# A change to a kernel

A Trainium2 kernel in Tile. Each change is traced through the code before it is run; then its result is given, and at the end why.

## The inputs

From the reference program:

~~~python
D_MODEL = 2048
BATCH = 1
SEQ = 512
DEPTH = 1
D_HGRN = D_MODEL // 2
HGRN_HEAD_DIM = 128
HGRN_HEADS = D_HGRN // HGRN_HEAD_DIM
D_POOL = D_MODEL - D_HGRN
POOL_WINDOWS = (2, 4, 8, 16)
POOL_GROUPS = len(POOL_WINDOWS)
POOL_GROUP_DIM = D_POOL // POOL_GROUPS
D_MIX = D_HGRN + D_POOL
D_IN = 4 * D_HGRN + D_POOL
D_FF = ((8 * D_MODEL // 3 + 255) // 256) * 256
CONV_WIDTH = 3
CHUNK = 64
N_MOD = 6
EPS = 1e-6
kernel_name = 'hymba_style_hgrn2_pool_hybrid'
_drawn_inputs = setup_inputs
def setup_inputs(seed: int = 0):
    key = jax.random.key(seed)
    ks = jax.random.split(key, 17)
    f32 = jnp.float32
    def nrm(k, shape, scale):
        return jax.random.normal(k, shape, f32) * scale
    def gain(k, shape):
        return 1.0 + 0.02 * jax.random.normal(k, shape, f32)
    return {
        'x': nrm(ks[0], (BATCH, SEQ, D_MODEL), 1.0),
        'c': nrm(ks[1], (BATCH, D_MODEL), 1.0),
        'ada_w': nrm(ks[2], (DEPTH, D_MODEL, N_MOD * D_MODEL), 0.5 * D_MODEL ** -0.5),
        'ada_b': nrm(ks[3], (DEPTH, N_MOD * D_MODEL), 0.01),
        'mix_norm_g': gain(ks[4], (DEPTH, D_MODEL)),
        'w_in': nrm(ks[5], (DEPTH, D_MODEL, D_IN), D_MODEL ** -0.5),
        'hgrn_lower_bounds': nrm(ks[6], (DEPTH, D_HGRN), 0.1),
        'hgrn_norm_g': gain(ks[7], (DEPTH, HGRN_HEAD_DIM)),
        'pool_w': nrm(ks[8], (DEPTH, POOL_GROUPS, POOL_GROUP_DIM, POOL_GROUP_DIM), POOL_GROUP_DIM ** -0.5),
        'pool_scale': gain(ks[9], (DEPTH, D_POOL)),
        'w_out': nrm(ks[10], (DEPTH, D_MIX, D_MODEL), D_MIX ** -0.5),
        'ffn_norm_g': gain(ks[11], (DEPTH, D_MODEL)),
        'w_up': nrm(ks[12], (DEPTH, D_MODEL, 2 * D_FF), D_MODEL ** -0.5),
        'conv_w': nrm(ks[13], (DEPTH, CONV_WIDTH, D_FF), CONV_WIDTH ** -0.5),
        'conv_b': nrm(ks[14], (DEPTH, D_FF), 0.01),
        'w_down': nrm(ks[15], (DEPTH, D_FF, D_MODEL), D_FF ** -0.5),
        'final_norm_g': gain(ks[16], (D_MODEL,)),
    }
def setup_inputs(seed=0):
    import zlib
    import numpy as np
    out = dict(_drawn_inputs(seed))
    spreads = {}
    factors = {'ada_b': 4.686,
     'mix_norm_g': 8.0,
     'hgrn_norm_g': 28.116,
     'pool_scale': 24.282,
     'ffn_norm_g': 23.299,
     'conv_b': 64.0,
     'final_norm_g': 8.374}
    for name, (base, spread) in spreads.items():
        noise = np.random.default_rng([zlib.crc32(name.encode()), seed]).standard_normal(out[name].shape)
        drawn = base * np.exp(spread * noise) if base else spread * noise
        out[name] = jnp.asarray(drawn.astype(out[name].dtype))
    for name, factor in factors.items():
        out[name] = (out[name] * factor).astype(out[name].dtype)
    return out
~~~

## The kernel

This version passes the check below. Parts that the changes do not touch are left out, as marked.

~~~python
from contextlib import ExitStack
from functools import partial
import concourse.bass as bass
import concourse.tile as tile
from concourse import mybir
from concourse._compat import with_exitstack
F32 = mybir.dt.float32
F32R = mybir.dt.float32r
U8 = mybir.dt.uint8
AF = mybir.ActivationFunctionType
ALU = mybir.AluOpType
P = 128
T = 512
KT = 16
# ... lines 15 to 22 stand in the diff
U = 1024
BORD = list(range(16))
C_G1, C_AB, C_G2, C_FG = 0, 16, 112, 128
# ... lines 26 to 45 stand in the diff
        return pm.tile([P, T], F32, tag="mm", name="mm")
    def sm_ps():
        return ph.tile([P, T], F32, tag="sm", name="sm")
    cs = cp.tile([P, C_N], F32, name="cs")
    mk = cp.tile([P, len(MASKED) * 256], U8, name="mk")
    ident = cs[:, C_ID:C_ID + P]
    eps = cp.tile([P, 1], F32, name="eps")
    V.memset(eps, EPS)
    ones_m = cp.tile([P, P], F32, name="ones_m")
    V.memset(ones_m, 1.0 / (P * KT))
    ones_h = cp.tile([P, P], F32, name="ones_h")
    V.memset(ones_h, 1.0 / (P * P))
    ca = [rp.tile([P, U], F32, tag="raw", name="ca") for _ in range(2)]
    for i in range(2):
        nc.sync.dma_start(ca[i], c[:, i * U:(i + 1) * U].partition_broadcast(P))
    for i in range(2):
        A.activation(ca[i], ca[i], AF.Silu)
    lbt = cp.tile([P, NH], F32, name="lbt")
    oml = cp.tile([P, NH], F32, name="oml")
    lp = cp.tile([P, NH], F32, name="lp")
    lr = cp.tile([P, NH], F32, name="lr")
    lraw = cs[:, C_LB:C_LB + NH]
    def exp_ln_table():
        tc.keep_in_program_order(A.preload_act_table_set("natural_log_exp_and_others"))
    exp_ln_table()
    mods = [cp.tile([P, KT], F32, name=f"mod{i}") for i in range(6)]
    def gemv(src, vec):
        a = sp.tile([P, 2], F32, tag="acc", bufs=4, name="acc")
        for i in range(2):
            r = rp.tile([P, U], F32, tag="raw", name="raw")
            nc.sync.dma_start(r, src[:, i * U:(i + 1) * U])
            V.scalar_tensor_tensor(out=r, in0=r, scalar=1.0, in1=vec[i], op0=ALU.mult, op1=ALU.mult,
                                   accum_out=a[:, i:i + 1])
        return a
    def ada_tile(m, k):
        a = gemv(ada[m * KT + k], ca)
        if (m, k) == (1, 0):
            nc.sync.dma_start(cs, cst)
# ... lines 84 to 116 stand in the diff
        E.matmul(o, wL, mH, start=False, stop=stop)
    def rstd_of(ps, n=T):
        r = tt(n=n)
        A.activation(r, ps, AF.Ln, bias=eps)
# ... lines 121 to 127 stand in the diff
        V.scalar_tensor_tensor(out=l, in0=src, scalar=sc, in1=h.bitcast(F32), op0=ALU.mult, op1=ALU.subtract)
        return h, l
    def split_shifted(src, sh):
        h, l = hl_tiles()
        A.activation(h, src, AF.Identity, bias=sh)
        V.scalar_tensor_tensor(out=l, in0=src, scalar=sh, in1=h.bitcast(F32), op0=ALU.add, op1=ALU.subtract)
        return h, l
    def split(src, pool=False):
        h, l = hl_tiles()
        A.copy(h, src)
        (G if pool else V).tensor_tensor(l, src, h.bitcast(F32), op=ALU.subtract)
        return h, l
    def sumsq(ssa, k, t, eng):
        if k == 0:
            A.activation(ssa, t, AF.Square)
        else:
            s = tt(n=t.shape[-1])
# ... lines 145 to 162 stand in the diff
    ssa = tt()
    a1 = cp.tile([P, KT], F32, name="a1")
    for k in range(KT):
        ada_tile(1, k)
        xt = tt()
        nc.sync.dma_start(xt, x[k])
        V.scalar_tensor_tensor(out=a1[:, k:k + 1], in0=mods[1][:, k:k + 1], scalar=1.0, in1=cs[:, C_G1 + k:C_G1 + k + 1],
                               op0=ALU.add, op1=ALU.mult)
        sumsq(ssa, k, xt, V)
        xs.append(xt)
        hs.append(split_scaled(xt, a1[:, k:k + 1]))
        for f in range(8):
            if f % 4 == 0:
# ... lines 176 to 182 stand in the diff
        G.tensor_copy(mk[:, i * 256:(i + 1) * 256].rearrange("p (n c) -> p n c", n=NCH),
                      mf[:, i * 64:(i + 1) * 64].unsqueeze(1).broadcast_to([P, NCH, 64]))
    V.tensor_tensor(lp, lraw, lraw, op=ALU.subtract)
    A.activation(lp, lp, AF.Exp)
    V.reciprocal(lr, lp)
    V.tensor_tensor(lp, lp, lr, op=ALU.mult)
    V.tensor_tensor(lbt, lp, lp, op=ALU.subtract)
    V.tensor_scalar(lbt, lbt, 0.0, 1.0, ALU.max, ALU.min)
    V.tensor_scalar(oml, lbt, -1.0, 1.0, ALU.mult, ALU.add)
    raw_z = {}
    for f in range(8):
        z = tt()
        if f == 0:
            A.copy(z, accs[0])
            nps = mm_ps()
            E.matmul(nps, ones_m, ssa, start=True, stop=True)
            rb0 = rstd_of(nps)
            V.tensor_tensor(z, z, rb0, op=ALU.mult)
        else:
# ... lines 202 to 208 stand in the diff
    biases = cp.tile([P, KT + 4], F32, name="biases")
    ngs = cp.tile([P, 1], F32, name="ngs")
    V.tensor_scalar(ngs, cs[:, C_NG:C_NG + 1], float(P) ** -0.5, None, ALU.mult)
    def log_sig(z):
        a = tt()
        A.activation(a, z, AF.Abs)
        A.activation(a, a, AF.Exp, scale=-1.0)
        A.activation(a, a, AF.Ln, bias=1.0)
        V.scalar_tensor_tensor(out=a, in0=z, scalar=0.0, in1=a, op0=ALU.min, op1=ALU.subtract)
        return a
    def silu_batch(items):
        for z, b in items:
            tc.keep_in_program_order(A.activation(z, z, AF.Silu, bias=b))
        exp_ln_table()
    def bias_col(f):
        b = BORD.index(f)
        return biases[:, b:b + 1]
    def biased(f):
        z = raw_z.pop(f)
        if f < KT:
            V.tensor_scalar(z, z, bias_col(f), None, ALU.add)
# ... lines 230 to 232 left out
    def have(hd, f):
        i = zi(hd, f)
        return nbias[0] > BORD.index(i) if i < KT else i in raw_z
    def fin_q(hd):
        if hd % 2 == 0:
            items = []
            for i in range(2):
                f = zi(hd + i, 0)
                qs[hd + i] = raw_z.pop(f)
                items.append((qs[hd + i], bias_col(f) if f < KT else 0.0))
            silu_batch(items)
        A.activation(qs[hd], qs[hd], AF.Copy, scale=oml[:, hd:hd + 1])
    def fin_f(hd):
        z = biased(zi(hd, 1))
        m = log_sig(z)
        r = tt()
        V.tensor_tensor(r, m, z, op=ALU.subtract)
        kk = tt()
        A.activation(kk, r, AF.Exp)
        A.activation(z, z, AF.Exp, scale=-1.0)
        A.activation(z, z, AF.Ln, scale=lbt[:, hd:hd + 1], bias=1.0)
        V.tensor_tensor(m, m, z, op=ALU.add)
# ... lines 255 to 257 left out
    def hgrn(hd):
        while not (have(hd, 1) and (hd % 2 or have(hd + 1, 0))):
            yield False
        fin_q(hd)
        yield False
# ... lines 263 to 266 left out
        X = {}
# ... lines 268 to 296 left out
        def lev_pe(li):
# ... lines 298 to 300 left out
            for n in range(NCH):
# ... lines 302 to 304 left out
                else:
                    for b in range(64 // h):
                        r0 = b * 2 * h
                        c0 = n * 64 + b * h
                        E.matmul(s[r0:r0 + h, c0:c0 + h], kt_[:, n * P + r0:n * P + r0 + h], qe[:, c0:c0 + h],
                                 start=True, stop=True)
        def lev_cp(li):
# ... lines 312 to 315 left out
            else:
                w = 2 * h
                for b in range(P // w):
                    src = s[b * w:b * w + h, :256].rearrange("p (n b h) -> p n b h", n=NCH, h=h)[:, :, b, :]
                    A.copy(chunks(sc[b * w:b * w + h])[:, :, b * w + h:b * w + w], src)
        def fin_vec():
            ce = chunks(c_)
            X["el"] = el = sp.tile([P, NCH], F32, tag="el", bufs=4, name="el")
# ... lines 324 to 328 left out
        def kt_pe():
            kd = X.pop("kd")
            X["kp"] = kp = sm_ps()
            for n in range(NCH - 1):
                E.transpose(kp[:, sls[n]], kd[:, sls[n]], ident)
        def kt_cp():
            X["kT"] = kT = tt()
            A.copy(kT[:, :3 * P], X.pop("kp")[:, :3 * P])
        def s_pe():
            kT, v = X.pop("kT"), vs[hd // 4]
            X["dS"] = dS = sm_ps()
            for n in range(NCH - 1):
                E.matmul(dS[:, sls[n]], kT[:, sls[n]], v[n][:, f0:f0 + P], start=True, stop=True)
        def s_cp():
            dS, el = X.pop("dS"), X.pop("el")
            X["S"] = S = tt()
            A.copy(S[:, sls[0]], dS[:, sls[0]])
            for n in range(1, NCH - 1):
                V.scalar_tensor_tensor(out=S[:, sls[n]], in0=S[:, sls[n - 1]], scalar=el[:, n:n + 1], in1=dS[:, sls[n]],
                                       op0=ALU.mult, op1=ALU.add)
        def o_pe():
            S, sc, v = X.pop("S"), X.pop("sc"), vs[hd // 4]
            X["o"] = o = sm_ps()
            for n in range(NCH):
                E.matmul(o[:, sls[n]], v[n][:, f0:f0 + P], sc[:, sls[n]], start=True, stop=n == 0)
                if n:
                    E.matmul(o[:, sls[n]], S[:, sls[n - 1]], q[:, sls[n]], start=False, stop=True)
        def o_cp():
            o = X.pop("o")
            X["sq"] = sq = tt()
            A.activation(sq, o, AF.Square)
            X["y"] = y = tt()
            A.activation(y, o, AF.Copy, scale=ngs)
        def n_pe():
            X["n"] = nrm = sm_ps()
            E.matmul(nrm, ones_h, X.pop("sq"), start=True, stop=True)
        def n_cp():
            y = X.pop("y")
            V.tensor_tensor(y, y, rstd_of(X.pop("n")), op=ALU.mult)
            ys[hd] = y
        def nop():
            pass
        stages = [(nop, diag_pe, diag_cp)]
        stages += [(partial(lev_vec, i), partial(lev_pe, i), partial(lev_cp, i)) for i in range(len(LEVELS))]
        stages += [(fin_vec, kt_pe, kt_cp)]
        for a, b in ((s_pe, s_cp), (o_pe, o_cp), (n_pe, n_cp)):
            stages += [(nop, nop, nop)] * 2 + [(nop, a, b)]
        for i in range(len(stages) + 4):
            while i == 2 + len(LEVELS) + 4 and hd // 4 not in vs:
                yield True
            if i >= 4:
                stages[i - 4][2]()
            if 2 <= i < len(stages) + 2:
                stages[i - 2][1]()
            if i < len(stages):
                stages[i][0]()
            yield i > len(LEVELS)
# ... lines 386 to 408 stand in the diff
        pooled[ui] = (h, l)
        yield
    POOLW = (2, 4, 8, 16)
    def pool_all():
        for gi in range(4):
            for k in range(2):
                while nbias[0] <= BORD.index(8 + 2 * gi + k):
                    yield
                yield from fin_u(2 * gi + k)
            r = rp.tile([P, U], F32, tag="raw", name="raw")
            nc.sync.dma_start(r[:, :T], pool_w[gi])
            h, l = tt(F32R), tt(F32R)
            A.copy(h, r[:, :T])
            V.tensor_tensor(l, r[:, :T], h.bitcast(F32), op=ALU.subtract)
            yield
            yield
            os = []
            for e in range(2):
                o = mm_ps()
                for k in range(2):
                    sl = slice(k * 256 + e * P, k * 256 + (e + 1) * P)
                    mm3(o, h[:, sl], l[:, sl], *pooled[2 * gi + k], k == 0, k == 1)
                os.append(o)
            yield
            for e in range(2):
                y = tt()
                i = 2 * gi + e
                A.activation(y, os[e], AF.Copy, scale=cs[:, C_PS + i:C_PS + i + 1])
                ys[NH + i] = y
            yield
    bg = []
    nbias = [0]
    def pump(n=1):
        for _ in range(n):
            i = 0
            while i < len(bg):
                r = next(bg[i], None)
                if r is None:
                    bg.pop(i)
                elif r:
# ... lines 449 to 452 left out
    def pump_pool():
        while pq:
            try:
                next(pq[0])
                break
            except StopIteration:
                pq.pop(0)
    def bcast_vec(m):
        ps = sm_ps()
        E.transpose(ps[:KT, :P], m, ident)
# ... lines 463 to 469 left out
            r = rp.tile([P, U], F32, tag="raw", name="sb")
# ... lines 471 to 481 left out
    def std_tile(srcs, o, side=None):
        n = len(srcs)
        for k in range(n):
            if k % 4 == 0:
                wH, wL = st.get()
            sl = slice((k % 4) * P, (k % 4 + 1) * P)
            mm3(o, wH[:, sl], wL[:, sl], srcs[k][0], srcs[k][1], k == 0, k == n - 1)
            if side is not None and k % 4 == 3:
                side()
    adaq = [(0, k) for k in range(KT)]
# ... lines 492 to 500 left out
    def ada_next():
        if adaq:
            ada_tile(*adaq.pop(0))
# ... lines 504 to 518 left out
        std_tile(hs, o, side=sd if f < 15 else resplit1)
        z = tt()
        V.tensor_tensor(z, o, rb0, op=ALU.mult)
        raw_z[f] = z
    hs = hs_new
# ... lines 524 to 527 left out
    def proj_i(g, side):
        o = [mm_ps() for _ in range(3)] + [sm_ps()]
        for k in range(KT):
            wH, wL = st.get()
# ... lines 532 to 547 left out
    for f in range(8, 16):
        o = mm_ps()
        std_tile(hs, o, side=sd)
        z = tt()
        A.copy(z, o)
        raw_z[f + 8] = z
        if f % 2:
            bg.append(hgrn(f // 2))
    proj_i(1, mk_side(pumps=0.75, adas=0.5, pools=0.5))
    for _ in bgen:
# ... lines 558 to 560 left out
    for hd in range(8):
        o = mm_ps()
        std_tile(hs, o, side=sd)
        t = tt()
        A.copy(t, o)
        gs.append(t)
    while pq:
        pump_pool()
    x1 = []
    hs = [split(ys.pop(k)) for k in range(NH, 2 * NH)]
# ... lines 571 to 573 left out
    def gate_y():
        for hd in range(8):
            if hd in ys and gs[hd] is not None:
                V.tensor_tensor(ys[hd], ys[hd], gs[hd], op=ALU.mult)
                gs[hd] = None
    for f in range(KT):
        xr = tt()
        nc.sync.dma_start(xr, x[f])
        o = mm_ps()
        std_tile(hs, o, side=sd)
        V.scalar_tensor_tensor(out=xr, in0=o, scalar=mods[2][:, f:f + 1], in1=xr, op0=ALU.mult, op1=ALU.add)
        x1.append(xr)
# ... lines 586 to 589 left out
    while bg:
        pump()
        gate_y()
    hs = [split(ys.pop(k)) for k in range(NH)]
    while len(adaq) > 2 * KT:
        ada_next()
    a2 = cp.tile([P, KT], F32, name="a2")
    V.scalar_tensor_tensor(out=a2, in0=mods[4], scalar=1.0, in1=cs[:, C_G2:C_G2 + KT], op0=ALU.add, op1=ALU.mult)
    h2 = []
    def scaled(k):
        h2.append(split_scaled(x1[k], a2[:, k:k + 1]))
    sd = mk_side(adas=0.5)
    ssa = tt()
    for f in range(KT):
        o = mm_ps()
        std_tile(hs, o, side=sd)
        V.scalar_tensor_tensor(out=x1[f], in0=o, scalar=mods[2][:, f:f + 1], in1=x1[f], op0=ALU.mult, op1=ALU.add)
# ... lines 607 to 632 stand in the diff
        w0, w1, w2 = (cs[:, C_CW + i * NJ + j:C_CW + i * NJ + j + 1] for i in range(3))
        A.activation(t, a, AF.Identity, scale=w2, bias=cs[:, C_CB + j:C_CB + j + 1])
        V.scalar_tensor_tensor(out=t[:, 1:], in0=a[:, :T - 1], scalar=w1, in1=t[:, 1:], op0=ALU.mult, op1=ALU.add)
# ... lines 636 to 669 stand in the diff
        a = gemv(w_qft[KT + i], vec2[0])
        V.tensor_tensor(biases[:, KT + i:KT + i + 1], a[:, 0:1], a[:, 1:2], op=ALU.add)
# ... lines 672 to 735 stand in the diff
        return np.ascontiguousarray(a)
    def cols(v):
        return v.reshape(-1, P).T
    x = ac(inputs["x"][0].T).reshape(KT, P, T)
    ada = ac(inputs["ada_w"][0].T).reshape(96, P, KT * P)
    def std(w):
        k, f = w.shape
        w = w.reshape(2, k // 2 // P, P, f // P, P).transpose(3, 0, 2, 1, 4)
        return ac(w).reshape(2 * (f // P), P, U)
    w = inputs["w_in"][0]
    seg = [w[:, i * 1024:(i + 1) * 1024] for i in range(5)]
    qf = np.stack([seg[0].reshape(2048, NH, P), seg[1].reshape(2048, NH, P)], axis=2)
    first = qf[:, :4].reshape(KT, P, U)
    second = std(qf[:, 4:].reshape(2048, U))
    wi = ac(seg[2].reshape(8, 2, P, 2, 512).transpose(3, 0, 2, 1, 4)).reshape(16, P, U)
    u = seg[4]
    w_in = np.concatenate([first, std(u), wi[:8], second, wi[8:], std(seg[3])], axis=0)
    qfu = np.concatenate([qf[:, :4].reshape(2048, 8, P), u.reshape(2048, 8, P)], axis=1)[:, BORD]
    up0 = np.stack([inputs["w_up"][0][:, (h * NJ + j) * P:(h * NJ + j + 1) * P] for j in range(2) for h in range(2)], axis=1)
    w_qft = ac(np.concatenate([qfu, up0], axis=1).transpose(1, 2, 0))
# ... lines 756 to 763 stand in the diff
        cols(inputs["mix_norm_g"][0]), cols(inputs["ada_b"][0]), cols(inputs["ffn_norm_g"][0]),
        cols(inputs["final_norm_g"]), cols(inputs["hgrn_lower_bounds"][0]), cols(inputs["hgrn_norm_g"][0]),
        cols(inputs["pool_scale"][0]), cols(cw[0]), cols(cw[1]), cols(cw[2]), cols(inputs["conv_b"][0]),
        np.eye(P, dtype=np.float32), np.broadcast_to((1.0 / (t + 1)).astype(np.float32), (P, 16)),
    ], axis=1)
    s = np.arange(P)[:, None]
    ms = []
    for h in MASKED:
        j = np.arange(64)[None, :]
# ... lines 773 to 786 stand in the diff
        args.append(nc.dram_tensor(f"in_{i}_dram", a.shape, _mybir.dt.from_np(a.dtype), kind="ExternalInput").ap())
    args.append(nc.dram_tensor("out_0_dram", (KT, P, T), F32, kind="ExternalOutput").ap())
    with _tile.TileContext(nc) as tc:
        trunk_kernel(tc, *args)
    r = _run(nc, [arrays], core_ids=[0])
    o = _np.asarray(r.results[0]["out_0_dram"])
    return _np.ascontiguousarray(o.reshape(KT * P, T).T).reshape(1, T, KT * P)
~~~

## The check

Each version is built for the chip and then run in the instruction-level simulator with its race detector on. The run must end, and the outputs must be finite and agree with the reference within bounds. A version can fail by a data race, a semaphore race, a deadlock, NaN or inf, wrong values, a read of memory that it has not written, or a refusal by the build. The simulator fills memory that was never written with NaN and refuses most reads of bytes that still belong to an earlier tile. Tile gives a tile its slot at its first write; tiles of one tag take their slots in the order in which the code first writes them, while other ready work may be reordered; a deadlock over slots is found when the kernel is built. The race detector takes semaphore waits and drains, with what follows from them, as order. Queue order serves between TensorE's matmuls and transposes, except in the row-tile case below; on another engine it does not order a compute instruction's write after an earlier compute instruction's read, whatever the distance. It also counts as data races, when nothing orders them, two engines on one PSUM bank and 32-partition quadrant, reads included; two matmuls from different row tiles of one tiling mode into one bank and quadrant; and two Pool instructions in which different Q7 cores both read or both write the same 16 partitions, the cores being counted from each operand's start partition. A wait on an engine's compute instruction covers its earlier compute instructions. Most reads of SBUF or PSUM bytes last written under another tensor's name are refused, padding included.

## Change 1, to the kernel above

~~~diff
--- before.py
+++ after.py
@@ -15,8 +15,7 @@
 NH = 8
 NCH = T // P
 NJ = 44
-JCH = (8, 8, 8, 8, 8, 4)
-TW = T + 16
+NP0 = 2
 EPS = 1e-6
 LEVELS = (1, 2, 4, 8, 16, 32, 64)
 MASKED = (1, 2, 4, 8, 16)
@@ -26,20 +25,19 @@
 C_LB, C_NG, C_PS, C_CW, C_CB = 144, 152, 153, 161, 293
 C_ID, C_IC, C_N = 337, 465, 481
 @with_exitstack
-def trunk_kernel(ctx: ExitStack, tc: tile.TileContext, x, c, ada, w_in, w_qft, pool_w, w_out, w_up, w_down, cst, msk, out):
+def trunk_kernel(ctx: ExitStack, tc: tile.TileContext, x, c, ada, w_in, w_qft, pool_w, w_out, w_up, wd0, wd1, cst, msk, out):
     nc = tc.nc
     V, A, G, E = nc.vector, nc.scalar, nc.gpsimd, nc.tensor
     cp = ctx.enter_context(tc.tile_pool(name="cp", bufs=1))
     sp = ctx.enter_context(tc.tile_pool(name="sp", bufs=1))
-    tp = ctx.enter_context(tc.tile_pool(name="tp", bufs=34))
-    hp = ctx.enter_context(tc.tile_pool(name="hp", bufs=16))
+    tp = ctx.enter_context(tc.tile_pool(name="tp", bufs=73))
     rp = ctx.enter_context(tc.tile_pool(name="rp", bufs=9))
-    wp = ctx.enter_context(tc.tile_pool(name="wp", bufs=4))
+    wp = ctx.enter_context(tc.tile_pool(name="wp", bufs=3))
     dp = ctx.enter_context(tc.tile_pool(name="dp", bufs=2, space=bass.MemoryType.DRAM))
     pm = ctx.enter_context(tc.tile_pool(name="pm", bufs=4, space=bass.MemoryType.PSUM))
     ph = ctx.enter_context(tc.tile_pool(name="ph", bufs=4, space=bass.MemoryType.PSUM))
     def tt(dt=F32, n=T):
-        return tp.tile([P, TW], dt, tag="t", name="t")[:, :n]
+        return tp.tile([P, T], dt, tag="t", name="t")[:, :n]
     def th():
         return sp.tile([P, 256], F32, tag="th", bufs=6, name="th")
     def mm_ps():
@@ -84,33 +82,33 @@
         b = cs[:, C_AB + m * KT + k:C_AB + m * KT + k + 1]
         V.scalar_tensor_tensor(out=mods[m][:, k:k + 1], in0=a[:, 0:1], scalar=a[:, 1:2], in1=b,
                                op0=ALU.add, op1=ALU.add)
+    def split_weights(r, n):
+        h = wp.tile([P, U], F32R, tag="wh", name="wh")[:, :n]
+        l = wp.tile([P, U], F32R, tag="wl", name="wl")[:, :n]
+        A.copy(h, r)
+        V.tensor_tensor(l, r, h.bitcast(F32), op=ALU.subtract)
+        return h, l
     class Stream:
         def __init__(self, aps, ahead, prep):
-            self.subs = [(i, h) for i, ap in enumerate(aps) for h in range(ap.shape[-1] // T)]
-            self.aps, self.ahead, self.prep, self.eng = aps, ahead, prep, V
+            self.aps, self.ahead, self.prep = aps, ahead, prep
             self.raw, self.hl, self.nr, self.np, self.i = {}, {}, 0, 0, -1
+        def load(self, upto):
+            while self.nr < len(self.aps) and self.nr <= upto:
+                r = rp.tile([P, U], F32, tag="raw", name="raw")
+                nc.sync.dma_start(r, self.aps[self.nr])
+                self.raw[self.nr] = r
+                self.nr += 1
         def get(self):
             self.i += 1
-            while self.nr < len(self.aps) and self.nr <= self.subs[min(self.i + self.prep, len(self.subs) - 1)][0] + self.ahead:
-                ap = self.aps[self.nr]
-                r = rp.tile([P, U], F32, tag="raw", name="raw")
-                nc.sync.dma_start(r[:, :ap.shape[-1]], ap)
-                self.raw[self.nr] = r
-                self.nr += 1
-            while self.np < len(self.subs) and self.np <= self.i + self.prep:
-                n, hf = self.subs[self.np]
-                r = self.raw[n][:, hf * T:(hf + 1) * T]
-                if self.np >= len(self.subs) - KT:
-                    h = hp.tile([P, T], F32R, tag="hh", name="hh")
-                    l = hp.tile([P, T], F32R, tag="hl", name="hl")
-                else:
-                    h = wp.tile([P, T], F32R, tag="wh", name="wh")
-                    l = wp.tile([P, T], F32R, tag="wl", name="wl")
-                A.copy(h, r)
-                self.eng.tensor_tensor(l, r, h.bitcast(F32), op=ALU.subtract)
-                self.hl[self.np] = (h, l)
+            n = (self.i + self.prep) // 2
+            self.load(n + self.ahead)
+            while self.np < len(self.aps) and self.np <= n:
+                self.hl[self.np] = split_weights(self.raw.pop(self.np), U)
                 self.np += 1
-            return self.hl.pop(self.i)
+            u, half = divmod(self.i, 2)
+            h, l = self.hl[u] if half == 0 else self.hl.pop(u)
+            sl = slice(half * T, (half + 1) * T)
+            return h[:, sl], l[:, sl]
     def mm3(o, wH, wL, mH, mL, start, stop):
         E.matmul(o, wH, mH, start=start, stop=False)
         E.matmul(o, wH, mL, start=False, stop=False)
@@ -121,7 +119,7 @@
         A.activation(r, r, AF.Exp, scale=-0.5)
         return r
     def hl_tiles():
-        return hp.tile([P, T], F32R, tag="hh", name="hh"), hp.tile([P, T], F32R, tag="hl", name="hl")
+        return (tp.tile([P, T], F32R, tag="t", name="hh"), tp.tile([P, T], F32R, tag="t", name="hl"))
     def split_scaled(src, sc):
         h, l = hl_tiles()
         A.activation(h, src, AF.Copy, scale=sc)
@@ -145,18 +143,7 @@
             A.activation(s, t, AF.Square)
             eng.tensor_tensor(ssa, ssa, s, op=ALU.add)
     units = [w_in[i] for i in range(80)] + [w_out[2 * f + i] for i in range(2) for f in range(KT)]
-    j0, ups, downs = 0, [], []
-    for jc in JCH:
-        ups.append([w_up[i] for i in range(4 * j0, 4 * (j0 + jc))])
-        downs.append([w_down[f][:, j0 * P:(j0 + jc) * P] for f in range(KT)])
-        j0 += jc
-    units += ups[0]
-    for i in range(len(JCH)):
-        if i + 1 < len(JCH):
-            units += ups[i + 1][:4]
-        units += downs[i]
-        if i + 1 < len(JCH):
-            units += ups[i + 1][4:]
+    units += [w_up[j, q] for j in range(NP0) for q in range(4)]
     st = Stream(units, ahead=0, prep=2)
     accs = [mm_ps() for _ in range(4)] + [sm_ps() for _ in range(4)]
     xs, hs = [], []
@@ -176,7 +163,7 @@
                 wH, wL = st.get()
             sl = slice((f % 4) * P, (f % 4 + 1) * P)
             mm3(accs[f], wH[:, sl], wL[:, sl], hs[k][0], hs[k][1], k == 0, k == KT - 1)
-    st.ahead, st.prep, st.eng = 1, 3, V
+    st.ahead, st.prep = 1, 3
     mf = tt(n=len(MASKED) * 64)
     nc.sync.dma_start(mf, msk)
     for i in range(len(MASKED)):
@@ -202,7 +189,7 @@
             V.tensor_tensor(z, accs[f], rb0, op=ALU.mult)
         raw_z[f] = z
     del accs
-    kb = [cp.tile([P, T], F32, name=f"kb{i}") for i in range(4)]
+    kb = [tt() for _ in range(4)]
     for b in kb:
         G.memset(b, 0.0)
     qs, ks, lfs, rs, vs, ys = {}, {}, {}, {}, {}, {}
@@ -386,23 +373,22 @@
     pooled = {}
     def fin_u(ui):
         w = POOLW[ui // 2]
-        b = tt(n=TW)
-        G.memset(b[:, 0:16], 0.0)
+        b = tt()
         bb = BORD.index(8 + ui)
-        V.tensor_scalar(b[:, 16:], raw_z.pop(8 + ui), biases[:, bb:bb + 1], None, ALU.add)
+        V.tensor_scalar(b, raw_z.pop(8 + ui), biases[:, bb:bb + 1], None, ALU.add)
         cur, sh = b, 1
         while sh < w:
-            nx = tt(n=TW)
-            lo = 2 * sh - 1
-            V.tensor_tensor(nx[:, lo:], cur[:, lo:], cur[:, lo - sh:TW - sh], op=ALU.add)
+            nx = tt()
+            V.tensor_tensor(nx[:, sh:], cur[:, sh:], cur[:, :T - sh], op=ALU.add)
+            G.tensor_copy(nx[:, :sh], cur[:, :sh])
             cur, sh = nx, 2 * sh
             if sh == 4:
                 yield
-        p = cur[:, 16:]
+        p = cur
         hd_ = sp.tile([P, 16], F32, tag="uh", bufs=2, name="uh")
         V.tensor_tensor(hd_[:, :w - 1], p[:, :w - 1], cs[:, C_IC:C_IC + w - 1], op=ALU.mult)
-        V.scalar_tensor_tensor(out=p, in0=p, scalar=1.0 / w, in1=b[:, 16:], op0=ALU.mult, op1=ALU.subtract)
-        V.tensor_tensor(p[:, :w - 1], hd_[:, :w - 1], b[:, 16:16 + w - 1], op=ALU.subtract)
+        V.scalar_tensor_tensor(out=p, in0=p, scalar=1.0 / w, in1=b, op0=ALU.mult, op1=ALU.subtract)
+        V.tensor_tensor(p[:, :w - 1], hd_[:, :w - 1], b[:, :w - 1], op=ALU.subtract)
         h, l = tt(F32R), tt(F32R)
         A.copy(h, p)
         V.tensor_tensor(l, p, h.bitcast(F32), op=ALU.subtract)
@@ -607,26 +593,21 @@
         sumsq(ssa, f, x1[f], V)
         if f < 8:
             scaled(f)
-    st.eng = V
     for k in range(8, KT):
         scaled(k)
-    todo, credit = [], [0.0]
     def up_mm(hs, mid=None, post=None):
         oa, ov = mm_ps(), mm_ps()
-        for k in range(0, KT, 4):
+        for kh in range(2):
             for o in (oa, ov):
-                wH, wL = st.get()
-                for i in range(4):
-                    sl = slice(i * P, (i + 1) * P)
-                    mm3(o, wH[:, sl], wL[:, sl], *hs[k + i], k + i == 0, k + i == KT - 1)
-            if k == 0 and mid is not None:
-                mid()
-            if post is not None:
-                post(k)
-            credit[0] = min(credit[0] + 0.8, 1.5)
-            if todo and credit[0] >= 1:
-                credit[0] -= 1
-                todo.pop(0)()
+                for k in (8 * kh, 8 * kh + 4):
+                    wH, wL = st.get()
+                    for i in range(4):
+                        sl = slice(i * P, (i + 1) * P)
+                        mm3(o, wH[:, sl], wL[:, sl], *hs[k + i], k + i == 0, k + i == KT - 1)
+                    if post is not None:
+                        post()
+                if o is oa and kh == 0 and mid is not None:
+                    mid()
         return oa, ov
     def glu(j, a, v):
         t = tt()
@@ -636,34 +617,144 @@
         V.scalar_tensor_tensor(out=t[:, 2:], in0=a[:, :T - 2], scalar=w0, in1=t[:, 2:], op0=ALU.mult, op1=ALU.add)
         A.activation(t, t, AF.Silu)
         V.tensor_tensor(t, t, v, op=ALU.mult)
-        h, l = tt(F32R), tt(F32R)
-        A.copy(h, t)
-        V.tensor_tensor(l, t, h.bitcast(F32), op=ALU.subtract)
-        return h, l
-    def up_tile(j):
-        return glu(j, *up_mm(hs))
-    rb2 = []
+        return t
+    Q5, P1, P7, P6, P2, Q3, Q4 = range(7)
+    SEQ = (Q5, P1, P7, P6, P2, Q3, Q4)
+    ENDSEQ = (Q5, P1, P6, P2, Q3, P7, Q4)
+    BANK = {Q5: "W", Q3: "W", P1: "X", P2: "X", P7: "Z", Q4: "Z", P6: "Y"}
+    class Fast:
+        def __init__(self, groups):
+            self.groups = groups
+            self.events = {}
+            self.hl, self.raw = {}, {}
+            self.at = -100
+            for n, (aps, seq) in enumerate(groups):
+                s = 7 * n
+                use = {i: s + seq.index(i) for i in range(7)}
+                self.put(use[Q5] - 10, partial(self.sum, n, "T", 1, 0))
+                self.put(use[Q5] - 2, partial(self.split, n, Q5, "T", 3))
+                self.put(use[P6] - 2, partial(self.split, n, P6, "T", 2))
+                self.put(use[Q4] - 2, partial(self.split, n, Q4, "T", None))
+                self.put(use[P7] - 10, partial(self.sum, n, "R", 1, 3))
+                self.put(use[P7] - 2, partial(self.split, n, P7, "R", None))
+                for i, q in ((P1, 0), (P2, 2), (Q3, 3)):
+                    self.put(use[i] - 7, partial(self.load, n, i, q))
+                    self.put(use[i] - 2, partial(self.split, n, i, i, None))
+        def put(self, step, fn):
+            self.events.setdefault(step, []).append(fn)
+        def load(self, n, key, q):
+            ap = self.groups[n][0][q]
+            r = rp.tile([P, U], F32, tag="raw", name="raw")[:, :ap.shape[-1]]
+            nc.sync.dma_start(r, ap)
+            self.raw[n, key] = r
+        def sum(self, n, key, q0, q1):
+            self.load(n, key, q0)
+            self.add(n, key, q1)
+        def add(self, n, key, q):
+            G.dma_start(self.raw[n, key], self.groups[n][0][q], accum_op=ALU.add)
+        def split(self, n, i, key, q):
+            r = self.raw[n, key]
+            self.hl[n, i] = split_weights(r, r.shape[-1])
+            if q is None:
+                del self.raw[n, key]
+            else:
+                self.add(n, key, q)
+        def upto(self, step):
+            for s in range(self.at + 1, step + 1):
+                for fn in self.events.pop(s, ()):
+                    fn()
+            self.at = max(self.at, step)
+    pairs = [(0, 2)] + [(2 + 4 * i, 4) for i in range((NJ // 2 - 2) // 4)]
+    groups = [([w_up[j, q] for q in range(4)], SEQ) for j in range(NP0, NJ)]
+    for ci, (p0, n) in enumerate(pairs):
+        for g in range(4):
+            end = ci == len(pairs) - 1 and g == 3
+            aps = [wd0[g, q] for q in range(4)] if n == 2 else [wd1[(ci - 1) * 4 + g, q] for q in range(4)]
+            groups.append((aps, ENDSEQ if end else SEQ))
+    fast = Fast(groups)
+    nstep = [0]
+    def product(n, i, opnd, subs, banks):
+        fast.upto(nstep[0])
+        nstep[0] += 1
+        wH, wL = fast.hl.pop((n, i))
+        o = banks[BANK[i]]
+        first = i in (Q5, P1, P7, P6)
+        m = len(opnd)
+        for s in range(subs):
+            os = o[:, s * 256:(s + 1) * 256]
+            for k in range(m):
+                sl = slice((s * m + k) * P, (s * m + k + 1) * P)
+                mH, mL = opnd[k]
+                st0 = first and s == 0 and k == 0
+                E.matmul(os, wH[:, sl], mH, start=st0, stop=False, skip_group_check=True)
+                E.matmul(os, wH[:, sl], mL, start=False, stop=False, skip_group_check=True)
+                E.matmul(os, wL[:, sl], mH, start=False, stop=k == m - 1, skip_group_check=True)
+    def new_banks():
+        return {"X": mm_ps(), "Z": mm_ps(), "Y": sm_ps(), "W": sm_ps()}
+    def split2(src):
+        h, l = split(src)
+        return [(h[:, i * 256:(i + 1) * 256], l[:, i * 256:(i + 1) * 256]) for i in range(2)]
+    rb2, raws = [], []
+    x1d = dp.tile([KT, P, T], F32, tag="x1d", name="x1d", bufs=1)
     def mid():
         ps = sm_ps()
         E.matmul(ps, ones_m, ssa, start=True, stop=True)
         rb2.append(rstd_of(ps))
-    raws, hs = [], []
-    def resplit2(k0):
-        for k in range(k0, k0 + 4):
+    for f in range(KT):
+        nc.sync.dma_start(x1d[f], x1[f])
+    hop = {i: [] for i in range(7)}
+    A1, A2 = [], []
+    def make_h():
+        for k in range(KT):
+            V.scalar_tensor_tensor(out=x1[k], in0=x1[k], scalar=a2[:, k:k + 1], in1=rb2[0], op0=ALU.mult, op1=ALU.mult)
+            if k % 2 == 0:
+                A1.append(tt())
+                A2.append(tt())
+            c = slice((k % 2) * 256, (k % 2 + 1) * 256)
+            A.activation(A1[-1][:, c], x1[k][:, :256], AF.Identity, bias=mods[3][:, k:k + 1])
+            A.activation(A2[-1][:, c], x1[k][:, 256:], AF.Identity, bias=mods[3][:, k:k + 1])
+            if k % 4 == 3:
+                yield
+        x1.clear()
+        S1 = []
+        for m in range(4):
             t = tt()
-            V.scalar_tensor_tensor(out=t, in0=x1[k], scalar=a2[:, k:k + 1], in1=rb2[0], op0=ALU.mult, op1=ALU.mult)
-            hs.append(split_shifted(t, mods[3][:, k:k + 1]))
-    for jj in range(2):
-        pr = up_mm(h2, mid if jj == 0 else None, resplit2 if jj == 1 else None)
+            V.tensor_tensor(t, A2[m], A2[m + 4], op=ALU.subtract)
+            S1.append(t)
+            hop[Q5] += split2(t)
+        yield
+        for m in range(4):
+            hop[P1] += split2(A1[m])
+        yield
+        for m in range(4):
+            V.tensor_tensor(A2[m], A1[m], A2[m], op=ALU.subtract)
+            hop[P7] += split2(A2[m])
+        yield
+        for m in range(4):
+            V.tensor_tensor(S1[m], A1[m], S1[m], op=ALU.subtract)
+            hop[P6] += split2(S1[m])
+        yield
+        for m in range(4):
+            hop[P2] += split2(A1[m + 4])
+        yield
+        for m in range(4):
+            V.tensor_tensor(A1[m + 4], A1[m + 4], S1[m], op=ALU.subtract)
+            hop[Q3] += split2(A1[m + 4])
+        yield
+        for m in range(4):
+            hop[Q4] += split2(A2[m + 4])
+    mh = make_h()
+    def mh_next():
+        next(mh, None)
+    for jj in range(NP0):
+        pr = up_mm(h2, mid if jj == 0 else None, mh_next if jj else None)
         for o in pr:
             z = tt()
             V.tensor_tensor(z, o, rb2[0], op=ALU.mult)
             raws.append(z)
-        while jj == 0 and len(adaq) > KT:
-            ada_next()
-    ssa = tt()
-    acts, j = [None, None], 2
-    vec2 = []
+        fast.upto(-8 + 4 * jj)
+    h2.clear()
+    vec2, acts = [], {}
     def bias2(i):
         if i == 0:
             vec2.append(bcast_vec(mods[3]))
@@ -672,64 +763,186 @@
         V.tensor_scalar(raws[i], raws[i], biases[:, KT + i:KT + i + 1], None, ALU.add)
         if i == 3:
             vec2.clear()
+    spill = [dp.tile([7, P, n * 256], F32, tag=f"sp{i}", name="spill", bufs=1) for i, (_, n) in enumerate(pairs)]
+    SLOT = {Q5: 0, P7: 1, P6: 2, Q3: 3, P1: 4, P2: 5, Q4: 6}
+    def done(j, t):
+        acts[j] = t
+        if j % 2 == 0:
+            return
+        te, to = acts.pop(j - 1), acts.pop(j)
+        ci = next(i for i, (p0, n) in enumerate(pairs) if p0 <= j // 2 < p0 + n)
+        c = (j // 2 - pairs[ci][0]) * 256
+        d = spill[ci]
+        s = tt()
+        V.tensor_tensor(s[:, :256], te[:, 256:], to[:, 256:], op=ALU.subtract)
+        V.tensor_tensor(s[:, 256:], te[:, :256], te[:, 256:], op=ALU.subtract)
+        s2 = tt()
+        V.tensor_tensor(s2[:, :256], te[:, :256], s[:, :256], op=ALU.subtract)
+        V.tensor_tensor(s2[:, 256:], to[:, :256], s2[:, :256], op=ALU.subtract)
+        for i0, src in ((0, s), (2, s2), (5, to)):
+            nc.sync.dma_start(d[i0:i0 + 2, :, c:c + 256].rearrange("i p t -> p i t"),
+                              src.rearrange("p (i t) -> p i t", i=2))
+        nc.sync.dma_start(d[4, :, c:c + 256], te[:, :256])
     def late(jj):
-        acts[jj] = glu(jj, raws[2 * jj], raws[2 * jj + 1])
-    todo += [partial(bias2, 0), partial(bias2, 1), partial(late, 0), partial(bias2, 2), partial(bias2, 3), partial(late, 1)]
+        done(jj, glu(jj, raws[2 * jj], raws[2 * jj + 1]))
+    todo = [partial(bias2, 0), partial(bias2, 1), partial(late, 0), partial(bias2, 2), partial(bias2, 3), partial(late, 1)]
     todo += [ada_next] * len(adaq)
-    last = len(JCH) - 1
-    for i, jc in enumerate(JCH):
-        while len(acts) < jc:
-            acts.append(up_tile(j))
-            j += 1
-        while i == 0 and todo:
-            todo.pop(0)()
-        nxt = []
-        if i < last:
-            nxt.append(up_tile(j))
-            j += 1
-        if i < last:
-            for f in range(KT):
-                o = mm_ps()
-                std_tile(acts, o)
-                V.scalar_tensor_tensor(out=x1[f], in0=o, scalar=mods[5][:, f:f + 1], in1=x1[f], op0=ALU.mult,
-                                       op1=ALU.add)
-            acts = nxt
-    exp_ln_table()
-    ws = []
-    HT = T // 2
-    for hf in range(2):
-        c0 = slice(hf * HT, (hf + 1) * HT)
-        xf = [x1[f][:, c0] for f in range(KT)]
-        sl2 = []
-        for f in range(KT):
-            if hf == 0:
-                ws.append(st.get())
-            wH, wL = ws[f]
-            o = mm_ps()[:, :HT]
-            n = len(acts)
-            for k in range(n):
-                sl = slice(k * P, (k + 1) * P)
-                mm3(o, wH[:, sl], wL[:, sl], acts[k][0][:, c0], acts[k][1][:, c0], k == 0, k == n - 1)
-            V.scalar_tensor_tensor(out=xf[f], in0=o, scalar=mods[5][:, f:f + 1], in1=xf[f], op0=ALU.mult, op1=ALU.add)
-            if f < KT - 2:
-                sumsq(ssa[:, c0], f, xf[f], V)
+    def up_group(n):
+        j = n + NP0
+        b = new_banks()
+        a, v = tt(), tt()
+        u, e = th(), th()
+        for i in SEQ:
+            if n == 0:
+                while len(hop[i]) < 8:
+                    next(mh, None)
+            product(n, i, hop[i], 1, b)
+            X, Y, Z, W = (b[k][:, :256] for k in "XYZW")
+            if i == P1:
+                A.copy(u, X)
+            elif i == P7:
+                A.copy(e, Z)
+                V.tensor_tensor(e, W, e, op=ALU.subtract)
+            elif i == P6:
+                V.tensor_tensor(u, u, Y, op=ALU.subtract)
+                V.tensor_tensor(v[:, 256:], e, u, op=ALU.subtract)
+            elif i == P2:
+                A.copy(a[:, :256], X)
+            elif i == Q3:
+                V.tensor_tensor(v[:, :256], W, u, op=ALU.subtract)
+            elif i == Q4:
+                V.tensor_tensor(a[:, 256:], Z, u, op=ALU.add)
+            if i in (P7, P2) and todo:
+                todo.pop(0)()
+        return j, a, v
+    pend = None
+    for n in range(NJ - NP0):
+        r = up_group(n)
+        if pend is not None:
+            done(pend[0], glu(*pend))
+        pend = r
+    done(pend[0], glu(*pend))
+    while todo:
+        todo.pop(0)()
+    opnds = {}
+    def reload(ci, i):
+        n = pairs[ci][1]
+        r = rp.tile([P, U], F32, tag="raw", name="raw")[:, :n * 256]
+        nc.sync.dma_start(r, spill[ci][SLOT[i]])
+        ops = []
+        for m in range(n // 2):
+            ops += split2(r[:, m * T:(m + 1) * T])
+        opnds[ci, i] = ops
+    g2 = mods[5]
+    ng2 = cp.tile([P, KT], F32, name="ng2")
+    V.tensor_scalar(ng2, g2, -1.0, None, ALU.mult)
+    F2, F5 = [None] * 4, [None] * 4
+    last = len(pairs) - 1
+    H = (slice(0, 256), slice(256, 512))
+    def gated(f, half, src, gate=g2):
+        V.scalar_tensor_tensor(out=x1[f][:, H[half]], in0=src, scalar=gate[:, f:f + 1], in1=x1[f][:, H[half]],
+                               op0=ALU.mult, op1=ALU.add)
+    ssa = tt()
+    squares = {0: [], 1: []}
+    nsq = [0, 0]
+    def finished(f, half, keep):
+        c0 = H[half]
+        xf = x1[f][:, c0]
+        if nsq[half] == 0:
+            A.activation(ssa[:, c0], xf, AF.Square)
+        else:
+            q = th()
+            A.activation(q, xf, AF.Square)
+            if keep:
+                squares[half].append(q)
             else:
-                sl2.append(tt(n=HT))
-                A.activation(sl2[-1], xf[f], AF.Square)
-        for f in range(KT):
-            A.activation(xf[f], xf[f], AF.Copy, scale=cs[:, C_FG + f:C_FG + f + 1])
-        ps = sm_ps()[:, :HT]
-        E.matmul(ps, ones_m, ssa[:, c0], start=True, stop=False)
-        E.matmul(ps, ones_m, sl2[0], start=False, stop=False)
-        E.matmul(ps, ones_m, sl2[1], start=False, stop=True)
-        rb = rstd_of(ps, HT)
+                V.tensor_tensor(ssa[:, c0], ssa[:, c0], q, op=ALU.add)
+        nsq[half] += 1
+        A.activation(xf, xf, AF.Copy, scale=cs[:, C_FG + f:C_FG + f + 1])
+    def norm_out(half):
+        c0 = H[half]
+        ps = sm_ps()[:, :256]
+        sq = [ssa[:, c0]] + squares[half]
+        for i, q in enumerate(sq):
+            E.matmul(ps, ones_m, q, start=i == 0, stop=i == len(sq) - 1)
+        rb = rstd_of(ps, 256)
         for g in range(4):
             ob = rp.tile([P, U], F32, tag="raw", name="ob")
             for i in range(4):
                 f = 4 * g + i
-                (G if i == 2 else V).tensor_tensor(ob[:, i * HT:(i + 1) * HT], xf[f], rb, op=ALU.mult)
+                (G if i == 2 else V).tensor_tensor(ob[:, i * 256:(i + 1) * 256], x1[f][:, c0], rb, op=ALU.mult)
             nc.sync.dma_start(out[4 * g:4 * g + 4, :, c0].rearrange("f p t -> p f t"),
                               ob.rearrange("p (f t) -> p f t", f=4))
+    n = NJ - NP0
+    for f in range(KT):
+        x1.append(tt())
+    for ci, (p0, m) in enumerate(pairs):
+        for g in range(4):
+            b = new_banks()
+            X, Y, Z, W = (b[k] for k in "XYZW")
+            if ci == 0:
+                F2[g], F5[g] = tt(), tt()
+            tail = ci == last and g == 3
+            if ci == last:
+                if g == 3:
+                    exp_ln_table()
+            fs = (2 * g, 2 * g + 1)
+            for k, i in enumerate(ENDSEQ if tail else SEQ):
+                if ci == 0 and g == 0:
+                    reload(0, i)
+                product(n, i, opnds[ci, i], 2, b)
+                if ci < last and g == 3:
+                    reload(ci + 1, i)
+                if ci == 0 and i == P1:
+                    for f in (*fs, fs[0] + 8, fs[1] + 8):
+                        nc.sync.dma_start(x1[f], x1d[f])
+                if i == Q5 and ci:
+                    V.tensor_tensor(F5[g], F5[g], W, op=ALU.subtract)
+                elif i == P1:
+                    if ci:
+                        V.tensor_tensor(F2[g], F2[g], X, op=ALU.add)
+                    else:
+                        A.copy(F2[g], X)
+                elif i == P7:
+                    if ci:
+                        V.tensor_tensor(F5[g], F5[g], Z, op=ALU.add)
+                    else:
+                        A.copy(F5[g], Z)
+                        V.tensor_tensor(F5[g], F5[g], W, op=ALU.subtract)
+                    if tail:
+                        V.tensor_tensor(F5[g], F5[g], F2[g], op=ALU.add)
+                elif i == P6:
+                    V.tensor_tensor(F2[g], F2[g], Y, op=ALU.subtract)
+                    if ci == last and not tail:
+                        V.tensor_tensor(F5[g], F5[g], F2[g], op=ALU.add)
+                elif i == P2:
+                    for s in range(2):
+                        gated(fs[s], 0, X[:, H[s]])
+                        if ci == last:
+                            finished(fs[s], 0, tail)
+                elif i == Q3:
+                    for s in range(2):
+                        gated(fs[s] + 8, 0, W[:, H[s]])
+                        if ci == last:
+                            gated(fs[s] + 8, 0, F2[g][:, H[s]], ng2)
+                            finished(fs[s] + 8, 0, tail)
+                    if ci == last and not tail:
+                        for s in range(2):
+                            gated(fs[s] + 8, 1, F5[g][:, H[s]], ng2)
+                            finished(fs[s] + 8, 1, False)
+                elif i == Q4:
+                    for s in range(2):
+                        gated(fs[s], 1, Z[:, H[s]])
+                        if ci == last:
+                            gated(fs[s], 1, F2[g][:, H[s]])
+                            finished(fs[s], 1, tail)
+                if tail and i == P7:
+                    for s in range(2):
+                        gated(fs[s] + 8, 1, F5[g][:, H[s]], ng2)
+                        finished(fs[s] + 8, 1, True)
+                    norm_out(0)
+            n += 1
+    norm_out(1)
 def _layout(inputs):
     import numpy as np
     def ac(a):
@@ -756,8 +969,13 @@
     pool_w = ac(inputs["pool_w"][0].reshape(4, 2, P, 256).transpose(0, 2, 1, 3)).reshape(4, P, 512)
     wo = inputs["w_out"][0]
     w_out = std(np.concatenate([wo[1024:], wo[:1024]], axis=0))
-    w_up = ac(inputs["w_up"][0].reshape(4, 4, P, 2, NJ, P).transpose(4, 0, 2, 3, 1, 5)).reshape(4 * NJ, P, U)
-    w_down = ac(inputs["w_down"][0].reshape(NJ, P, KT, P).transpose(2, 1, 0, 3)).reshape(KT, P, NJ * P)
+    w_up = ac(inputs["w_up"][0].reshape(2, 8, P, 2, NJ, P).transpose(4, 0, 3, 2, 1, 5)).reshape(NJ, 4, P, U)
+    wd = inputs["w_down"][0].reshape(NJ // 2, 2, P, 2, 4, 2, P)
+    def down(p):
+        n = len(p)
+        return ac(p.transpose(4, 1, 3, 2, 5, 0, 6)).reshape(4, 4, P, 2 * n * P)
+    wd0 = down(wd[:2])
+    wd1 = np.concatenate([down(wd[2 + 4 * i:6 + 4 * i]) for i in range(5)], axis=0)
     cw = inputs["conv_w"][0]
     t = np.arange(16)
     cst = np.concatenate([
@@ -773,14 +991,14 @@
         tpos = (j // h) * 2 * h + h + j % h
         ms.append(((s // (2 * h) == tpos // (2 * h)) & (s % (2 * h) < h)).astype(np.float32))
     msk = np.concatenate(ms, axis=1)
-    return [x, ac(inputs["c"]), ada, ac(w_in), w_qft, pool_w, w_out, w_up, w_down, ac(cst), ac(msk)]
+    return [x, ac(inputs["c"]), ada, ac(w_in), w_qft, pool_w, w_out, w_up, wd0, wd1, ac(cst), ac(msk)]
 def kernel(**inputs):
     import numpy as _np
     import concourse.bacc as _bacc
     import concourse.tile as _tile
     from concourse import mybir as _mybir
     from concourse.bass_utils import run_bass_kernel_spmd as _run
-    nc = _bacc.Bacc("TRN2", target_bir_lowering=False, num_devices=1)
+    nc = _bacc.Bacc("TRN2", target_bir_lowering=False, num_devices=1, dynamic_dma_scratch_size=4096)
     arrays, args = {}, []
     for i, a in enumerate(_layout({k: _np.asarray(v) for k, v in inputs.items()})):
         arrays[f"in_{i}_dram"] = a
~~~

### Trace

1. Inventory of the diff, in order.
 - Constants: `JCH` and `TW` go; `NP0 = 2` arrives.
 - Pools: `tp` 73 slots of 2048 B; `hp` gone; `wp` 3 slots with `U`-wide tiles; scratch size 4096.
 - `Stream`: splits whole 1024-column units.
 - `hl_tiles` and `kb` draw from tag "t".
 - `fin_u`: the 16-column pad goes; a Pool copy of the head arrives.
 - `up_mm`: new unit order.
 - `Fast`: tag "raw", Pool accumulating DMAs, seven products per group in banks X, Z (mm) and Y, W (sm).
 - `make_h`, `done` with DRAM `spill`, `x1d`, the down loop with `F2`/`F5`, `finished`, `norm_out`.
 - Host layout of `w_up`, `wd0`, `wd1`.

2. SBUF space, in bytes per partition. tp is 73*2048 = 149504. wp is 3*2*4096 = 24576. rp is 9*4096 = 36864. sp is 6144+128+128+128 = 6528. cp is 1952+1280+32+1024+128+384+64+96+32+64 = 5056, plus `ng2` 64 = 5120. The sum is 222592. The limit is 229376-4096 less small reserves, about 225,100, so about 2,500 are free. The old sum is 71808+65536+16384+36864+6528+5056+8192 = 210368 against about 212,800, so about 2,400 were free. Any tile in left-out lines fitted in about 2,400 and still fits.

3. Stream and wp. At i=2u, `(i+3)//2` = u+1; at 2u+1 it is u+2. Units u, u+1, u+2 are live: 3 slots. In `Fast`, each step splits the tile used two steps later, so x, x+1, x+2 are live, again 3. The use indices of a group are all different, so one split falls on each step.

4. Are nine raw slots enough? Loads and last splits of a group at step s: T s-10..s+4, R s-8..s, P1 s-6..s-1, P2 s-3..s+2, Q3 s-2..s+3. Step 6 holds T1, T2, R1, R2, P1, P2, Q3: about 7. `ca` pins 2 more while ada tiles remain, and `vec2` appears to pin 2 from step 2 to step 16. That is 11 in code order, above 9.

5. Does step 4 give a cycle? The tag orders only first writes; splits and products that are ready may run before a blocked load. At the load of Q3(2) (split 17), tiles with last split below 17 can all drain, since their raws exist. Forced live are T2 (18), T3 (25), `ca` 2 and `vec2` 2: six. At Q3(1) (split 10), T1 and T2 give the same. At P1(3) (split 20), R3 and T3 do. A gemv tile adds one and depends on no later raw. The forced count stays at or below 9, so this costs stalls, not a deadlock.

6. Tag "t". Before, 34+32 slots plus 4 `kb` made 70; now 73. At `make_h`, h2 32 + x1 16 + A1/A2 16 + rb2 1 + raws 2 = at most 67, since x1 tiles free as A1/A2 fill. Posts 5 to 8 run in kh=1, when h2[0..7] are free: 16+16+3+12+8+8 = 63 after post 7. Group 0 at Q3: 48+4+4+4+4+2 = 66; at Q4: 56+4+4+2 = 66. Steady state is 56 plus about 10. The down phase needs about 16+8+32 plus temporaries. Early projection phases rest partly on left-out lines.

7. Algebra of the up product. With a,b,c,d = q0,q2,q1,q3, the weights are Q5 a+c, P6 a+c+d, Q4 a+b+c+d, P7 c+d. The operands are B12-B22, B11-B12+B22, B22, B11-B12; Q3 has d and B21-B11+B12-B22. With u = P1-P6: P1+P2 = aB11+bB21. Q5+Q3-u leaves cB11+dB21. Q5-P7-u leaves cB12+dB22. P7+Q4+u leaves aB12+bB22. All four match `a` and `v`.

8. Bank state. P1, P7, Q5 and P6 start with `st0`; P2, Q4 and Q3 add into X, Z, W. `A.copy(u, X)` and the Z and W reads are traced before the adding products, and Tile orders them by bank. In the down phase sub 1 never starts: sub 0's first matmul clears the bits of the whole 2 KiB bank, so sub 1 overwrites and then adds, as the Trainium skill's PSUM page states. Sub 1 comes after sub 0 in the same queue. No V instruction takes two PSUM inputs.

9. Down phase. wd index q is 2*parity+fhalf, columns (s, pair), matching `(s * m + k) * P`. Slots: 0 is te2-to2, 1 te1-te2, 2 te1-s, 3 to1-s2, 4 te1, 5 and 6 to. These agree with `SLOT`. F2 sums P1-P6; F5 sums P7-Q5, then adds F2 and is gated by `ng2`. In the tail, ENDSEQ puts P7 after P6, and the addition of F2 follows at P7. Each `finished` follows the last `gated` of its piece.

10. th slots. The tail keeps 4 squares for half 0 and 2 for half 1 before `norm_out(0)`: six of six. The next needs half 0's release, and those matmuls need no th tile.

11. Who writes `mods[3]` before `make_h`? The ada loop after jj=0 is gone. At most 32 ada tiles remain before the second out projection. Its 16 tiles call `side` twice each, 32 calls at 0.5, so 16 drain and 16 remain for mods[5]. `mk_side` and the queue order are left out; the count agrees with `bias2`, which needs the same vector. The todo drain completes mods[5] before `g2` is used.

12. `x1d`: stores are traced before `make_h` overwrites x1, so the old residual is kept. Loads come at P1, before `gated` at P2.

13. Accumulating DMAs: fp32 to fp32, and issued from Pool, which the Trainium skill's DMA page requires for accumulation. Does an add meet an unfinished load or a split still reading? Both touch the same tile, and Tile inserts completion waits for RAW, WAW and WAR. Source and destination shapes agree, 1024 or 512 columns.

14. `fin_u`: columns below sh copy `cur`, the rest add `cur[:T-sh]`, equal to zero padding. Every column is written. `p` is the last `nx`, never `b`, since w is at least 2.

15. `up_mm`: units run kh0 a, kh0 v, kh1 a, kh1 v; the host gives q = 2*kh+half. They match. PSUM needs 4+4 banks with two of each tag per group.

16. Weighing. No fault was followed to the end. The riskiest new access is the accumulating write into a raw tile just split. It is closed by Tile's dependency on `self.raw[n, key]`, which the copy and subtract in `split_weights` read. What remains is slot order in left-out lines and rounding growth in the seven-product scheme, softened by the high/low splits. The forecast is a pass.

Verdict before the run: it passes the check (chance of passing: 77 in 100).

### Result

The version passed the check. It also gave the right result on a Trainium2 chip.

## Why change 1 passed

A near version deadlocked:

~~~text
DeadlockException: Deadlock detected!
Tile t_3149 (needed by I-3150, InstActivation from kernel.py::346) is waiting for a slot of tag 't' (without tag= or offset=, a tile's tag is its name) of pool 'tp' (bufs=66); all of that tag's slots are held by hh_1539, hh_1543, hh_1547, hh_1551, hh_1573, hh_1577, hh_1581, hh_1585, hh_1601, hh_1605, hh_1609, hh_1613, hh_1635, hh_1639, hh_1643, hh_1647, hl_1540, hl_1544, hl_1548, hl_1552, hl_1574, hl_1578, hl_1582, hl_1586, hl_1602, hl_1606, hl_1610, hl_1614, hl_1636, hl_1640, hl_1644, hl_1648, t_1353, t_1443, t_1524, t_1651, t_1977, t_1979, t_1981, t_1983, t_2097, t_2212, t_2345, t_2485, t_26 [cut]
[cut]
~~~

From that version to this one:

~~~diff
--- before.py
+++ after.py
@@ -31,7 +31,7 @@
     cp = ctx.enter_context(tc.tile_pool(name="cp", bufs=1))
     sp = ctx.enter_context(tc.tile_pool(name="sp", bufs=1))
-    tp = ctx.enter_context(tc.tile_pool(name="tp", bufs=66))
+    tp = ctx.enter_context(tc.tile_pool(name="tp", bufs=73))
     rp = ctx.enter_context(tc.tile_pool(name="rp", bufs=9))
-    wp = ctx.enter_context(tc.tile_pool(name="wp", bufs=4))
+    wp = ctx.enter_context(tc.tile_pool(name="wp", bufs=3))
     dp = ctx.enter_context(tc.tile_pool(name="dp", bufs=2, space=bass.MemoryType.DRAM))
     pm = ctx.enter_context(tc.tile_pool(name="pm", bufs=4, space=bass.MemoryType.PSUM))
@@ -633,6 +633,6 @@
                 use = {i: s + seq.index(i) for i in range(7)}
                 self.put(use[Q5] - 10, partial(self.sum, n, "T", 1, 0))
-                self.put(use[Q5] - 2, partial(self.split, n, Q5, "T", 2))
-                self.put(use[P6] - 2, partial(self.split, n, P6, "T", 3))
+                self.put(use[Q5] - 2, partial(self.split, n, Q5, "T", 3))
+                self.put(use[P6] - 2, partial(self.split, n, P6, "T", 2))
                 self.put(use[Q4] - 2, partial(self.split, n, Q4, "T", None))
                 self.put(use[P7] - 10, partial(self.sum, n, "R", 1, 3))
~~~

The place most likely to break was tag "t". `hl_tiles`, `kb` and every `tt()` now draw from one pool, where the old kernel had 34 `tp` slots, 16+16 `hp` slots and four `kb` tiles in `cp`: 70 tiles. `bufs=73` covers all 70; the near version had `bufs=66`.

Its message names the holders: 16 `hh`, 16 `hl`, then `t` tiles up to the cut. That is 32 slots for one set of split operands. `t_1977` to `t_1983` are numbered after the split operands and two apart, a tile and an instruction each, so they are likely four tiles that each take a copy at the end of `proj_i`. They are not `kb`, whose four tiles are made back to back and earlier in the code; any `kb` holders stand past the cut. The waiter is an activation; carrying the printed line numbers over, it is likely `A.activation(sq, o, AF.Square)` in `o_cp`, so a head's background stage starves while the projections hold their operands.

The extra slots are paid for by `wp` at `bufs=3`: 73*2048 + 3*8192 = 174080 bytes. With four `wp` slots the known total would be 222592 + 8192 = 230784, above the limit of about 225,100. Three suffice because only units u, u+1 and u+2 live at once. The deciding rule comes from the message: a tile waits for a slot of its tag while all are held. The exact peak lies partly in left-out lines, so that 73 suffices is shown by the pass; no run with 67 to 72 is shown. The repair also swaps the quarters that `Fast` adds after the Q5 and P6 splits. That has no part in the deadlock, but by step 7 the P6 weights must be a+c+d, with d = q3, so the near version's order would have given wrong values had it been built.

The trace in hindsight. Step 6 decided it: 73 slots against the old 70. It counted at most 67 tiles at `make_h`, a bound already above the near version's 66, and 63 after post 7. The message, however, likely points to the earlier projection phase with its `hgrn` stages, which the step left open as resting "partly on left-out lines". The pass settles that doubt, the approximate raw-slot argument of steps 4 and 5, and the unseen tiles in step 2's space sum. Step 11's ada order also rested on left-out lines, and the `vec2` pins in step 4 on a guess. The rounding doubt in step 16 is settled for these inputs.

To carry over. When separate pools and persistent tiles are merged into one tag, add up every old slot and moved tile and compare that with the new `bufs`, then check in bytes what was cut elsewhere to pay for it.
